# A change to a kernel

A Trainium2 kernel in Tile. Each change is traced through the code before it is run; then its result is given, and at the end why.

## The inputs

From the reference program:

~~~python
D_MODEL = 1024
BATCH = 1
SEQ = 2048
DEPTH = 1
DEC_BATCH = 8
DEC_SEQ = 1
PAST_LEN = 16384
PAGE_SIZE = 128
BRANCH_WIDTH = D_MODEL // 2
SSM_WIDTH = BRANCH_WIDTH
SSM_GROUP = 16
SSM_GROUPS = SSM_WIDTH // SSM_GROUP
SSM_STATE = 64
POOL_WIDTH = BRANCH_WIDTH
POOL_WINDOWS = (2, 4, 8, 16)
POOL_GROUPS = len(POOL_WINDOWS)
POOL_GROUP_WIDTH = POOL_WIDTH // POOL_GROUPS
POOL_HIST = max(POOL_WINDOWS) - 1
N_MEM = 256
MEM_HEADS = 4
MEM_HEAD_DIM = BRANCH_WIDTH // MEM_HEADS
MEM_WIDTH = MEM_HEADS * MEM_HEAD_DIM
N_BRANCH = 3
IN_WIDTH = SSM_WIDTH + POOL_WIDTH + MEM_WIDTH + N_BRANCH * D_MODEL
D_FF = -(-(8 * D_MODEL) // (3 * 256)) * 256
RMS_EPS = 1e-6
DT_MIN = 1e-3
DT_MAX = 1e-1
kernel_name = "hybrid_s5_pool_memxattn_step"
~~~

The reference program's inputs, by name, type and shape:

~~~text
x_prompt: float32 [1, 2048, 1024]
x_sample: float32 [8, 1, 1024]
mem_prompt: float32 [1, 256, 1024]
cache_mem_k: float32 [1, 8, 256, 4, 128]
cache_mem_v: float32 [1, 8, 256, 4, 128]
state_ssm_re: float32 [1, 8, 32, 64]
state_ssm_im: float32 [1, 8, 32, 64]
state_pool: float32 [1, 8, 15, 512]
g_mix_pre: float32 [1, 1024]
g_mix_post: float32 [1, 1024]
g_ffn_pre: float32 [1, 1024]
g_ffn_post: float32 [1, 1024]
g_mem: float32 [1, 1024]
w_in: float32 [1, 1024, 4608]
w_kv: float32 [1, 1024, 1024]
ssm_lam_re: float32 [1, 32, 64]
ssm_lam_im: float32 [1, 32, 64]
ssm_log_dt: float32 [1, 32]
ssm_b_re: float32 [1, 32, 64, 16]
ssm_b_im: float32 [1, 32, 64, 16]
ssm_c_re: float32 [1, 32, 16, 64]
ssm_c_im: float32 [1, 32, 16, 64]
ssm_d: float32 [1, 512]
ssm_w_glu: float32 [1, 512, 512]
ssm_b_glu: float32 [1, 512]
pool_w: float32 [1, 4, 128, 128]
pool_scale: float32 [1, 512]
w_branch_up: float32 [1, 3, 512, 1024]
w_out: float32 [1, 1024, 1024]
w_ffn_in: float32 [1, 1024, 5632]
w_ffn_out: float32 [1, 2816, 1024]
~~~

## The kernel

This version passes the check below. Parts that the changes do not touch are left out, as marked.

~~~python
import math
from contextlib import ExitStack
import numpy as np
import concourse.bass as bass
import concourse.bacc as bacc
import concourse.tile as tile
from concourse import mybir
from concourse.bass_utils import run_bass_kernel_spmd
from concourse.masks import make_identity
F32 = mybir.dt.float32
F32R = mybir.dt.float32r
I32 = mybir.dt.int32
# ... lines 13 to 15 left out
MUL, ADD, SUB = ALU.mult, ALU.add, ALU.subtract
P = 128
SEQ = 2048
DM = 1024
KD = DM // P
TQ = 512
NQ = SEQ // TQ
NCK = TQ // 4
NS = 8
QS = 1
BW = 512
NB = BW // P
DFF = 2816
NF = DFF // P
FCH = (6, 6, 5, 5)
FOFF = (0, 6, 12, 17)
NMEM = 256
NH = 4
W520 = TQ + NS
EPS = 1e-6
# ... lines 36 to 64 stand in the diff
        return NB * P
    if key[0] == "fo":
        return FCH[key[1]] * P
    return KD * P
def trunk(ctx, tc, nc, I, O):
    V, S, G, T = nc.vector, nc.scalar, nc.gpsimd, nc.tensor
    pool = ctx.enter_context(tc.tile_pool(name="sb", bufs=1))
# ... lines 72 to 79 stand in the diff
        return f"{tag}_{uid[0]}"
    def slot(tag, dt=F32):
        n = nm(tag)
        return pool.tile([P, SIZE.get(tag, W520)], dt, tag=tag, name=n, bufs=BUFS[tag])
    def small(shape, tag, bufs=1, dt=F32):
        n = nm(tag)
        return pool.tile(shape, dt, tag=tag, name=n, bufs=bufs)
    def psum():
        n = nm("pa")
        return psp.tile([P, 512], F32, tag="pa", name=n, bufs=6)
    def psum2():
        n = nm("pb")
        return psp.tile([P, 512], F32, tag="pb", name=n, bufs=2)
    def dram(shape, name):
        return drp.tile(shape, F32, tag=name, name=name, bufs=1)
    def f(ap):
        return ap.bitcast(F32)
    def split(dst_hi, dst_lo, src):
        S.activation(dst_hi, src, AF.Copy)
        V.tensor_tensor(dst_lo, src, f(dst_hi), SUB)
    def blocks(q):
        return [(0, 256), (256, 264)] if q == QS else [(0, 512)]
    def width(q):
        return W520 if q == QS else TQ
    ident = small([P, P], "ident")
    make_identity(nc, ident)
    ones = small([P, P], "ones")
# ... lines 107 to 109 left out
    g_pre, g_post, g_fpre, g_fpost, g_mem = (gv[:, i, :] for i in range(5))
# ... lines 111 to 117 left out
    carry = [small([P, 16], "carry_re"), small([P, 16], "carry_im")]
    for c in carry:
        V.memset(c, 0.0)
    d_kt = dram([P, NH * NMEM], "d_kt")
    d_v = dram([P, 2 * BW], "d_v")
    d_ops = dram([4, 7, P, 512], "d_ops")
# ... lines 124 to 132 stand in the diff
        n = _ncols(key)
        raw = slot("wr")
        if key[0] == "KT":
            src = d_kt
        elif key[0] == "V":
            src = d_v
        else:
            src = I["w_all"][_WIDX[key]]
        nc.sync.dma_start(raw[:, :n], src[:, :n])
        hi, lo = slot("wh", F32R), slot("wl", F32R)
        split(hi[:, :n], lo[:, :n], raw[:, :n])
        wstate["buf"][i] = (hi, lo)
    def wget(*key):
        i = wstate["cur"]
        assert seq[i] == key, (seq[i], key)
        while wstate["emit"] <= min(i + AHEAD, len(seq) - 1):
            w_emit(wstate["emit"])
            wstate["emit"] += 1
        wstate["cur"] += 1
        return wstate["buf"].pop(i)
    def mm3(out, wh, wl, rh, rl, start, stop):
        T.matmul(out, lhsT=wh, rhs=rh, start=start, stop=False)
        T.matmul(out, lhsT=wh, rhs=rl, start=False, stop=False)
        T.matmul(out, lhsT=wl, rhs=rh, start=False, stop=stop)
    def mmk(q, ps, w, act, off=0, first=True, last=True):
        hi, lo = w
        nk = len(act)
        bl = blocks(q)
        for k in range(nk):
            sl = slice(off + k * P, off + (k + 1) * P)
            st, sp = first and k == 0, last and k == nk - 1
            ah, al = act[k]
            for p_, (o, n) in zip(ps, bl):
                T.matmul(p_[:, :n], lhsT=hi[:, sl], rhs=ah[:, o:o + n], start=st, stop=False)
                T.matmul(p_[:, :n], lhsT=hi[:, sl], rhs=al[:, o:o + n], start=False, stop=False)
            for p_, (o, n) in zip(ps, bl):
                T.matmul(p_[:, :n], lhsT=lo[:, sl], rhs=ah[:, o:o + n], start=False, stop=sp)
    def pst(q):
# ... lines 171 to 196 stand in the diff
            xt = load_x(q, k)
            if k == 0:
                S.activation(st[:, :n], xt[:, :n], AF.Square)
            else:
# ... lines 201 to 209 stand in the diff
            V.scalar_tensor_tensor(t[:, :n], xt[:, :n], g_pre[:, k:k + 1], rb[:, :n], MUL, MUL)
# ... lines 211 to 217 stand in the diff
            nc.sync.dma_start(mt[i][:, :512], I["mem_t"][:, i, :])
        st, sq = slot("tmp"), slot("tmp")
        S.activation(st[:, :512], mt[0][:, :512], AF.Square)
        for i in range(1, 4):
            sq = slot("tmp")
# ... lines 223 to 225 left out
        rb = slot("rb")
# ... lines 227 to 250 left out
        for i in range(4):
            wh, wl = wget("wv", i)
# ... lines 253 to 260 left out
        for m in range(2):
            t = slot("tmp")
            S.activation(t[:, :BW], pv[m], AF.Copy)
# ... lines 264 to 270 stand in the diff
        V.scalar_tensor_tensor(r, k, -0.693359375, src, MUL, ADD)
        V.scalar_tensor_tensor(r, k, 2.12194440e-4, r, MUL, ADD)
        V.tensor_scalar(p, r, 1.0 / 5040.0, None, MUL)
        for c in (1.0 / 720, 1.0 / 120, 1.0 / 24, 1.0 / 6, 0.5, 1.0):
            V.scalar_tensor_tensor(p, p, c, r, ADD, MUL)
# ... lines 276 to 282 stand in the diff
        for bits in (5, 13, 21):
            c = math.floor(rest * 2.0 ** bits) / 2.0 ** bits
# ... lines 285 to 303 left out
    def s5_params():
        lam = small([P, 3, 16], "lam")
        nc.sync.dma_start(lam, I["lam"])
        lr, li, ld = (lam[:, i, :] for i in range(3))
# ... lines 308 to 314 stand in the diff
        V.tensor_tensor(th[:, 0, :], li, dt_, MUL)
        for m in range(1, 9):
            V.tensor_scalar(th[:, m, :], th[:, 0, :], float(2 ** m), None, MUL)
        mg = small([P, 2, 16], "mg")
# ... lines 319 to 354 left out
    def s5_operators(pre):
# ... lines 356 to 358 left out
        eye = small([P, 16], "eye")
        nc.sync.dma_start(eye, I["eye16"])
# ... lines 361 to 366 stand in the diff
            br_, bi_, cr_, ci_ = (pr[:, i] for i in range(4))
            wk = slot("tmp")
            wv = wk[:, :512].rearrange("p (w r c) -> p w r c", w=8, r=4)
            t0, t1, bbr, bbi = (wv[:, i] for i in range(4))
# ... lines 371 to 380 left out
            for k in range(1, 4):
                a_r, a_i = apow[k]
                V.tensor_tensor(t0, bbr, bc(a_r, g), MUL)
                V.tensor_tensor(t1, bbi, bc(a_i, g), MUL)
                V.tensor_tensor(Bv[0][:, :, 3 - k, :], t0, t1, SUB)
# ... lines 386 to 403 stand in the diff
            ps = psum2()
# ... lines 405 to 410 left out
            dg = kt[:, 64:128].rearrange("p (r c) -> p r c", r=4)
# ... lines 412 to 419 stand in the diff
                    n = 16 * (t + 1)
# ... lines 421 to 426 stand in the diff
                a_r, a_i = apow[t + 1]
                V.tensor_tensor(t0, cr_, bc(a_r, g), MUL)
                V.tensor_tensor(t1, ci_, bc(a_i, g), MUL)
                V.tensor_tensor(Wv[0][:, :, t, :], t0, t1, SUB)
                V.tensor_tensor(t0, cr_, bc(a_i, g), MUL)
                V.tensor_tensor(t1, ci_, bc(a_r, g), MUL)
# ... lines 433 to 447 stand in the diff
            S3 = ts_[:, :512].rearrange("p (r n) -> p r n", r=4)
            sl4 = slice(4 * g, 4 * g + 4)
            V.tensor_copy(C3[:, :, 0], cs[:, 2, sl4])
            V.tensor_copy(S3[:, :, 0], sn[:, 2, sl4])
            for j in range(7):
                n = 1 << j
                cb = cs[:, 2 + j, sl4].unsqueeze(2).to_broadcast([P, 4, n])
                sb_ = sn[:, 2 + j, sl4].unsqueeze(2).to_broadcast([P, 4, n])
# ... lines 456 to 469 stand in the diff
        for i in range(4):
            wh, wl = wget("us", i)
            for kk in range(2):
                k = 2 * i + kk
                sl = slice(kk * BW, (kk + 1) * BW)
                hi, lo = h[k]
                st, sp = k == 0, k == KD - 1
                outs = [(ps[s], slice(s * P, (s + 1) * P)) for s in range(4)]
                if pss is not None:
                    outs.append((pss[:NS, :], slice(TQ, W520)))
                for o, cs_ in outs:
                    T.matmul(o, lhsT=hi[:, cs_], rhs=wh[:, sl], start=st, stop=False)
                    T.matmul(o, lhsT=hi[:, cs_], rhs=wl[:, sl], start=False, stop=False)
                    T.matmul(o, lhsT=lo[:, cs_], rhs=wh[:, sl], start=False, stop=sp)
        U = [slot("U") for _ in range(4)]
        for s in range(4):
            for g in range(4):
                dst = U[g][:, :512].rearrange("p (x s c) -> p x s c", x=8, s=4)[:, :, s, :]
                src = ps[s][:, g * P:(g + 1) * P].rearrange("p (x c) -> p x c", x=8)
                if g % 2:
                    S.activation(dst, src, AF.Copy)
                else:
# ... lines 492 to 514 stand in the diff
            for i in range(4):
# ... lines 516 to 521 stand in the diff
        V.tensor_tensor(t0, Sn, e[1], MUL)
# ... lines 523 to 546 stand in the diff
        for i in range(4):
            sl = slice(i * P, (i + 1) * P)
# ... lines 549 to 572 stand in the diff
            uv = u[:NS, :512].rearrange("p (x s c) -> p x s c", x=8, s=4)
            G.memset(u[:NS, :512], 0.0)
            V.tensor_copy(uv[:, :, s, :], us[:, g * P:(g + 1) * P].rearrange("p (x c) -> p x c", x=8))
            pu = psum2()
# ... lines 577 to 581 left out
        h0 = small([P, 2, 4, NS], "h0", 1)
# ... lines 583 to 588 left out
        ev = pe[:, :8 * NS].rearrange("p (c r b) -> p c r b", c=2, r=4)
        hn = small([P, 2, 4, NS], "hn", 1)
        tt_ = small([P, 2, 4, NS], "hnt", 1)
        gs = slice(4 * g, 4 * g + 4)
# ... lines 593 to 596 left out
        V.tensor_tensor(hn[:, 0], hn[:, 0], ev[:, 0], ADD)
        V.tensor_tensor(hn[:, 1], h0[:, 1], a_r, MUL)
        V.tensor_tensor(tt_[:, 1], h0[:, 0], a_i, MUL)
# ... lines 600 to 623 stand in the diff
        for i in range(2):
            w = wget("gl", i)
            for mi in range(2):
                m = 2 * i + mi
                ps = pst(q)
                mmk(q, ps, w, act, off=mi * NB * P)
                t = slot("tmp")
                for p_, sl in each(q, ps):
                    S.activation(t[:, sl], p_, AF.Sigmoid, bias=bglu[:, m:m + 1])
                V.tensor_tensor(t[:, :n], t[:, :n], yT[m][:, :n], MUL)
                hi, lo = slot("br", F32R), slot("br", F32R)
                split(hi[:, :n], lo[:, :n], t[:, :n])
                out.append((hi, lo))
        return out
    def pool_project(q, m, h):
        n = width(q)
        w = wget("up", m)
        ps = pst(q)
        mmk(q, ps, w, h)
        pbt = slot("tmp")
        pb = pbt[:, :528].rearrange("p (s c) -> p s c", s=4)
        for i, (p_, (o, nn)) in enumerate(zip(ps, blocks(q))):
# ... lines 646 to 669 left out
        pd = slot("tmp")
        V.scalar_tensor_tensor(pd[:, :TQ].rearrange("p (s c) -> p s c", s=4), A[:, :, 4:132], 1.0 / win,
                               pb[:, :, 4:132], MUL, SUB)
        if q == QS:
# ... lines 674 to 676 left out
            nc.sync.dma_start(O["sp"][:, m], hs[:, :, 1:16])
# ... lines 678 to 684 stand in the diff
        ps = pst(q)
        mmk(q, ps, w, [pd], off=m * P)
        hi, lo = slot("br", F32R), slot("br", F32R)
        sc = pscale[:, m:m + 1]
        for p_, sl in each(q, ps):
            S.activation(hi[:, sl], p_, AF.Copy, scale=sc)
            V.scalar_tensor_tensor(lo[:, sl], p_, sc, f(hi[:, sl]), MUL, SUB)
        return hi, lo
    def q_project(q, m, h, qs):
        w = wget("uq", m)
        ps = pst(q)
        mmk(q, ps, w, h)
        hi, lo = slot("br", F32R), slot("br", F32R)
        for p_, sl in each(q, ps):
            e = min(sl.stop, TQ)
            nn = e - sl.start
            S.activation(hi[:, sl.start:e], p_[:, :nn], AF.Copy)
            V.tensor_tensor(lo[:, sl.start:e], p_[:, :nn], f(hi[:, sl.start:e]), SUB)
# ... lines 703 to 713 stand in the diff
                ts_ = slice((2 * half + j) * P, (2 * half + j + 1) * P)
                o = ps[:, j * NMEM:(j + 1) * NMEM]
                T.matmul(o, lhsT=hi[:, ts_], rhs=KT[0][:, ks], start=True, stop=False)
# ... lines 717 to 722 left out
            for j in range(2):
                sl = slice(j * NMEM, (j + 1) * NMEM)
                S.activation(e[:, sl], ps[:, sl], AF.Exp, bias=mx[:, j:j + 1], scale=SCALE, accum_out=mx[:, 2 + j:3 + j])
            V.reciprocal(mx[:, 4:6], mx[:, 2:4])
# ... lines 727 to 736 stand in the diff
        for mt in range(2):
            vs = slice(mt * BW + m * P, mt * BW + (m + 1) * P)
            mm3(po, Vw[0][:, vs], Vw[1][:, vs], pT[2 * mt][:, :TQ], pT[2 * mt + 1][:, :TQ], mt == 0, mt == 1)
# ... lines 740 to 746 stand in the diff
        S.activation(qrow, pt[:NH * NS, :P], AF.Copy)
        nc.sync.dma_start(d_qs, qrow)
        sc = small([P, 2, NS, NH], "sc")
        qv = d_qs.rearrange("(h b) d -> b h d", b=NS)
        for b in range(NS):
            qb = slot("xr")
            nc.sync.dma_start(qb[:, :512].rearrange("p (h d) -> p h d", h=NH),
                              qv[b].unsqueeze(0).to_broadcast([P, NH, P]))
            for mt in range(2):
                kc = slot("xr")
# ... lines 757 to 762 stand in the diff
        mx = small([NH * NS, 4], "smx")
        V.tensor_reduce(mx[:, 0:1], pp[:NH * NS, :NMEM], AX, ALU.max)
        V.tensor_scalar(mx[:, 0:1], mx[:, 0:1], -SCALE, None, MUL)
        e = small([NH * NS, NMEM], "se_s")
        S.activation(e, pp[:NH * NS, :NMEM], AF.Exp, bias=mx[:, 0:1], scale=SCALE, accum_out=mx[:, 1:2])
# ... lines 768 to 773 stand in the diff
            for hp in range(2):
                pb = slot("xr")
                nc.sync.dma_start(pb[:, :512].rearrange("p (h m) -> p h m", h=2),
                                  dv[b, 2 * hp:2 * hp + 2].unsqueeze(0).to_broadcast([P, 2, NMEM]))
                vc = slot("xr")
# ... lines 779 to 842 stand in the diff
        for m in range(KD):
            w = wget("wo", m)
            ps = pst(q)
            mmk(q, ps, w, mg)
# ... lines 847 to 886 stand in the diff
            wa = wget("fa", fi)
            pa = pst(q)
            mmk(q, pa, wa, h2)
# ... lines 890 to 905 stand in the diff
            mmk(q, ps, w, ft)
            if c == 0:
                z.append(slot("acc"))
            for p_, sl in each(q, ps):
                if c == 0:
# ... lines 911 to 952 stand in the diff
_OUTS = {
    "y_t": (NQ, P, KD, TQ), "ys_t": (P, KD, NS), "hp": (P, 2, 16), "pp": (P, NB, 4, 4),
    "mk": (P, NH, NMEM), "mv": (P, 2, BW), "hs": (P, 2, 16, NS), "sp": (P, NB, NS, 15),
# ... lines 956 to 1025 left out
def kernel(**inputs):
    arrays = _pack({k: np.asarray(v) for k, v in inputs.items()})
    nc = bacc.Bacc("TRN2", target_bir_lowering=False, num_devices=1)
    I = {k: nc.dram_tensor("in_" + k, v.shape, F32, kind="ExternalInput").ap() for k, v in arrays.items()}
# ... lines 1030 to 1037 left out
    pp = o["pp"].transpose(3, 2, 1, 0).reshape(16, BW)[1:].reshape(1, 1, 15, BW)
    mk = o["mk"].transpose(2, 1, 0).reshape(1, 1, NMEM, NH, P)
    mv = o["mv"].reshape(P, 2, NH, P).transpose(1, 0, 2, 3).reshape(1, 1, NMEM, NH, P)
    hs = [o["hs"][:, i].reshape(2, 64, 16, NS).transpose(3, 2, 0, 1).reshape(1, NS, 32, 64) for i in range(2)]
    sp = o["sp"].transpose(2, 3, 1, 0).reshape(1, NS, 15, BW)
    return tuple(np.ascontiguousarray(v) for v in (y, ys, hp[0], hp[1], pp, mk, mv, hs[0], hs[1], sp))
~~~

## The check

Each version is built for the chip and then run in the instruction-level simulator with its race detector on. The run must end, and the outputs must be finite and agree with the reference within bounds. A version can fail by a data race, a semaphore race, a deadlock, NaN or inf, wrong values, a read of memory that it has not written, or a refusal by the build. The simulator fills memory that was never written with NaN and refuses most reads of bytes that still belong to an earlier tile. Tile gives a tile its slot at its first write; tiles of one tag take their slots in the order in which the code first writes them, while other ready work may be reordered; a deadlock over slots is found when the kernel is built.

## Change 1, to the kernel above

~~~diff
--- before.py
+++ after.py
@@ -36,29 +36,44 @@
 SCALE = P ** -0.5
 GELU_K = 2.0 * math.sqrt(2.0 / math.pi)
 MAGIC = 1.5 * 2.0 ** 23
-AHEAD = 2
+AHEAD = 4
+ORDER = ((1, 2, 0), (0, 1, 2), (0, 1, 2), (0, 1, 2))
 def _weight_plan():
-    setup = [("wk", h) for h in range(NH)] + [("wv", i) for i in range(4)]
-    main = [("us", i) for i in range(4)]
-    main += [("up", m) for m in range(NB)]
-    main.insert(8, ("pw",))
-    main += [("uq", 0), ("KT",), ("V",)] + [("uq", m) for m in range(1, NH)]
-    main += [("gl", i) for i in range(2)]
-    for b in range(3):
+    us = [("us", i) for i in range(4)]
+    glu = [("gl", i) for i in range(2)]
+    proj = [("uq", 0), ("uq", 1), ("KT",), ("V",), ("uq", 2), ("uq", 3)]
+    proj += [("up", m) for m in range(NB)] + [("pw",)]
+    def gates(b):
+        r = []
         for j in range(KD):
             if j % 2 == 0:
-                main.append(("ub", b, j // 2))
-            main.append(("gt", b, j))
-    main += [("wo", m) for m in range(KD)]
+                r.append(("ub", b, j // 2))
+            r.append(("gt", b, j))
+        return r
+    wo = [("wo", m) for m in range(KD)]
+    ffn = []
     for c in range(len(FCH)):
         for f in range(FOFF[c], FOFF[c] + FCH[c]):
-            main += [("fa", f), ("fb", f)]
+            ffn += [("fa", f), ("fb", f)]
         if c > 0:
-            main += [("fo", c - 1, m) for m in range(KD)]
-    main += [("fo", len(FCH) - 1, m) for m in range(KD)]
-    return setup, main
-_SETUP, _MAIN = _weight_plan()
-_STORED = [k for k in _SETUP + _MAIN if k[0] not in ("KT", "V")]
+            ffn += [("fo", c - 1, m) for m in range(KD)]
+    ffn += [("fo", len(FCH) - 1, m) for m in range(KD)]
+    seq = [("wk", h) for h in range(NH)] + [("wv", i) for i in range(4)] + us
+    for q in range(NQ):
+        if q > 0:
+            seq += glu
+        seq += proj
+        for b in ORDER[q]:
+            if q == 0 and b == 0:
+                seq += glu
+            seq += gates(b)
+        seq += wo
+        if q + 1 < NQ:
+            seq += us
+        seq += ffn
+    return seq
+_SEQ = _weight_plan()
+_STORED = [k for k in dict.fromkeys(_SEQ) if k[0] not in ("KT", "V")]
 _WIDX = {k: i for i, k in enumerate(_STORED)}
 def _ncols(key):
     if key[0] == "pw":
@@ -72,8 +87,8 @@
     psp = ctx.enter_context(tc.tile_pool(name="ps", bufs=1, space=bass.MemoryType.PSUM))
     drp = ctx.enter_context(tc.tile_pool(name="dr", bufs=1, space=bass.MemoryType.DRAM))
     uid = [0]
-    BUFS = {"h": 16, "br": 24, "acc": 8, "xr": 4, "U": 6, "G": 4, "PT": 4, "tmp": 6, "rb": 1,
-            "ops": 7, "wr": 2, "wh": 3, "wl": 3}
+    BUFS = {"h": 16, "br": 24, "acc": 8, "xr": 3, "U": 7, "G": 2, "PT": 4, "tmp": 7, "rb": 1, "rb2": 1,
+            "ops": 4, "wr": 2, "wh": 4, "wl": 4}
     SIZE = {"tmp": 528, "ops": 512, "G": 512, "wr": 1024, "wh": 1024, "wl": 1024}
     def nm(tag):
         uid[0] += 1
@@ -124,9 +139,18 @@
     d_x2 = dram([NQ, KD, P, W520], "d_x2")
     d_qs = dram([NH * NS, P], "d_qs")
     d_ps = dram([NH * NS, NMEM], "d_ps")
-    seq = list(_SETUP)
-    for _ in range(NQ):
-        seq += _MAIN
+    d_rb = dram([NQ, P, W520], "d_rb")
+    background = []
+    def step(n=1):
+        while n > 0 and background:
+            try:
+                next(background[0])
+                n -= 1
+            except StopIteration:
+                background.pop(0)
+    def flush():
+        step(1 << 30)
+    seq = _SEQ
     wstate = {"emit": 0, "cur": 0, "buf": {}}
     def w_emit(i):
         key = seq[i]
@@ -171,26 +195,40 @@
         return [psum() for _ in blocks(q)]
     def each(q, ps):
         return [(p_[:, :n], slice(o, o + n)) for p_, (o, n) in zip(ps, blocks(q))]
+    def rsqrt_core(d, v, n):
+        a = slot("tmp")[:, :n]
+        V.tensor_scalar(d.bitcast(I32), v.bitcast(I32), -0.5, float(0x5F3759DF), MUL, ADD)
+        V.tensor_scalar(v, v, -0.5, None, MUL)
+        for _ in range(3):
+            V.tensor_tensor(a, d, d, MUL)
+            V.tensor_tensor(a, a, v, MUL)
+            V.scalar_tensor_tensor(d, a, 1.5, d, ADD, MUL)
     def rsqrt_mean(dst, sums, bl):
         for o, n in bl:
             ps = psum2()
             T.matmul(ps[:, :n], lhsT=ones, rhs=sums[:, o:o + n], start=True, stop=True)
-            v, a = slot("tmp")[:, :n], slot("tmp")[:, :n]
+            v = slot("tmp")[:, :n]
+            V.tensor_scalar(v, ps[:, :n], 1.0 / DM, EPS, MUL, ADD)
+            rsqrt_core(dst[:, o:o + n], v, n)
+    def rsqrt_scaled(dst, sums, r, bl):
+        for o, n in bl:
+            ps = psum2()
+            T.matmul(ps[:, :n], lhsT=ones, rhs=sums[:, o:o + n], start=True, stop=True)
+            v = slot("tmp")[:, :n]
             d = dst[:, o:o + n]
-            V.tensor_scalar(v, ps[:, :n], 1.0 / DM, EPS, MUL, ADD)
-            V.tensor_scalar(d.bitcast(I32), v.bitcast(I32), -0.5, float(0x5F3759DF), MUL, ADD)
-            V.tensor_scalar(v, v, -0.5, None, MUL)
-            for _ in range(3):
-                V.tensor_tensor(a, d, d, MUL)
-                V.tensor_tensor(a, a, v, MUL)
-                V.scalar_tensor_tensor(d, a, 1.5, d, ADD, MUL)
+            rr = r[:, o:o + n]
+            V.tensor_tensor(v, rr, ps[:, :n], MUL)
+            V.tensor_tensor(v, v, rr, MUL)
+            V.tensor_scalar(v, v, 1.0 / DM, EPS, MUL, ADD)
+            rsqrt_core(d, v, n)
+            V.tensor_tensor(d, d, rr, MUL)
     def load_x(q, k):
         t = slot("xr")
         nc.sync.dma_start(t[:, :TQ], I["x_t"][q, :, k, :])
         if q == QS:
             nc.sync.dma_start(t[:, TQ:], I["xs_t"][:, k, :])
         return t
-    def norm_x(q):
+    def norm_stats(q):
         n = width(q)
         st = slot("tmp")
         for k in range(KD):
@@ -201,9 +239,16 @@
                 sq = slot("tmp")
                 S.activation(sq[:, :n], xt[:, :n], AF.Square)
                 G.tensor_tensor(st[:, :n], st[:, :n], sq[:, :n], ADD)
+            if k % 2:
+                yield
         rb = slot("rb")
         rsqrt_mean(rb, st, blocks(q))
-        h = []
+        nc.sync.dma_start(d_rb[q, :, :n], rb[:, :n])
+        yield
+    def norm_apply(q, h):
+        n = width(q)
+        rb = slot("rb")
+        nc.sync.dma_start(rb[:, :n], d_rb[q, :, :n])
         for k in range(KD):
             xt = load_x(q, k)
             t = slot("tmp")
@@ -211,7 +256,7 @@
             hi, lo = slot("h", F32R), slot("h", F32R)
             split(hi[:, :n], lo[:, :n], t[:, :n])
             h.append((hi, lo))
-        return h
+            yield
     def mem_kv():
         mt = [slot("br") for _ in range(4)]
         for i in range(4):
@@ -264,7 +309,7 @@
             nc.sync.dma_start(d_v[:, m * BW:(m + 1) * BW], t[:, :BW])
             nc.sync.dma_start(O["mv"][:, m, :], t[:, :BW])
     def exp_precise(dst, src, n):
-        k, r, p = (small([P, 144], "se", 3)[:, :n] for _ in range(3))
+        k, r, p = (slot("tmp")[:, :n] for _ in range(3))
         V.tensor_scalar(k, src, 1.0 / math.log(2.0), MAGIC, MUL, ADD)
         V.tensor_scalar(k, k, -MAGIC, None, ADD)
         V.tensor_scalar(k, k, -126.0, 127.0, ALU.max, ALU.min)
@@ -276,7 +321,7 @@
         V.tensor_scalar(k.bitcast(I32), k, float(2 ** 23), float(127 * 2 ** 23), MUL, ADD)
         V.scalar_tensor_tensor(dst, p, 1.0, k, ADD, MUL)
     def sincos(sn, cs, th, n):
-        k, h2, p = (small([P, 144], "se", 3)[:, :n] for _ in range(3))
+        k, h2, p = (slot("tmp")[:, :n] for _ in range(3))
         V.tensor_scalar(k, th, 1.0 / (2.0 * math.pi), MAGIC, MUL, ADD)
         V.tensor_scalar(k, k, -MAGIC, None, ADD)
         rest = 2.0 * math.pi
@@ -308,7 +353,7 @@
         w = small([P, 12, 16], "s5w")
         dt_, mag, den, fr, fi, t0, t1, zr = (w[:, i, :] for i in range(8))
         exp_precise(dt_, ld, 16)
-        th = small([P, 9, 16], "th")
+        th = slot("tmp")[:, :144].rearrange("p (a b) -> p a b", a=9)
         ex = small([P, 2, 16], "ex")
         V.tensor_tensor(ex[:, 0, :], lr, dt_, MUL)
         V.tensor_scalar(ex[:, 1, :], ex[:, 0, :], 4.0, None, MUL)
@@ -361,6 +406,7 @@
         def bc(a, g):
             return a[:, 4 * g:4 * g + 4].unsqueeze(2).to_broadcast([P, 4, 16])
         for g in range(4):
+            yield
             bt = slot("tmp")
             nc.sync.dma_start(bt[:, :256], I["bc_s5"][:, g, :])
             pr = bt[:, :256].rearrange("p (w r c) -> p w r c", w=4, r=4)
@@ -386,18 +432,19 @@
                 V.tensor_tensor(t0, bbi, bc(a_r, g), MUL)
                 V.tensor_tensor(t1, bbr, bc(a_i, g), MUL)
                 V.tensor_tensor(Bv[1][:, :, 3 - k, :], t0, t1, ADD)
-            BD = [slot("acc"), slot("acc")]
+            yield
+            BD = [slot("br"), slot("br")]
             for c in range(2):
                 bd = BD[c][:, :512].rearrange("p (r h s c) -> p r h (s c)", r=4, h=2, s=4)
-                V.memset(BD[c][:, :512], 0.0)
+                G.memset(BD[c][:, :512], 0.0)
                 bsrc = Bc[c][:, :256].rearrange("p (r x) -> p r x", r=4)
                 for h in range(2):
                     sl = slice(64 * h, 64 * h + 64)
-                    V.tensor_copy(bd[sl, :, h, :], bsrc[sl])
+                    S.activation(bd[sl, :, h, :], bsrc[sl], AF.Copy)
                 ps = psum2()
                 for i in range(4):
                     T.transpose(ps[:, i * P:(i + 1) * P], BD[c][:, i * P:(i + 1) * P], ident)
-                ev = slot("acc")
+                ev = slot("br")
                 S.activation(ev[:, :512], ps, AF.Copy)
                 nc.sync.dma_start(d_ops[g, c], ev[:, :512])
             V.tensor_scalar(t1, ci_, -1.0, None, MUL)
@@ -412,8 +459,8 @@
             V.tensor_tensor(dg, dpp[:, 4 * g:4 * g + 4].unsqueeze(2).to_broadcast([P, 4, 16]),
                             eye.unsqueeze(1).to_broadcast([P, 4, 16]), MUL)
             V.tensor_tensor(ktv, dg, ps[:, :64].rearrange("p (r c) -> p r c", r=4), ADD)
-            tp = slot("acc")
-            V.memset(tp[:, :512], 0.0)
+            tp = slot("br")
+            G.memset(tp[:, :512], 0.0)
             tpv = tp[:, :512].rearrange("p (r t h c) -> p r h t c", r=4, h=2, t=4)
             for h in range(2):
                 for t in range(4):
@@ -421,6 +468,7 @@
                     src = 64 * h + 16 * (3 - t)
                     nc.sync.dma_start(tpv[64 * h:64 * h + n, :, h, t, :], ktv[src:src + n])
             nc.sync.dma_start(d_ops[g, 2], tp[:, :512])
+            yield
             Wc = [slot("tmp"), slot("tmp")]
             Wv = [t[:, :256].rearrange("p (r s c) -> p r s c", r=4, s=4) for t in Wc]
             for t in range(4):
@@ -433,15 +481,16 @@
                 V.tensor_tensor(t0, t0, t1, ADD)
                 V.tensor_scalar(Wv[1][:, :, t, :], t0, -1.0, None, MUL)
             for c in range(2):
-                wd = slot("acc")
-                V.memset(wd[:, :512], 0.0)
+                wd = slot("br")
+                G.memset(wd[:, :512], 0.0)
                 wdv = wd[:, :512].rearrange("p (r t h c) -> p r h t c", r=4, h=2, t=4)
                 wsrc = Wc[c][:, :256].rearrange("p (r t c) -> p r t c", r=4, t=4)
                 for h in range(2):
                     sl = slice(64 * h, 64 * h + 64)
-                    V.tensor_copy(wdv[sl, :, h, :], wsrc[sl])
+                    S.activation(wdv[sl, :, h], wsrc[sl], AF.Copy)
                 nc.sync.dma_start(d_ops[g, 3 + c], wd[:, :512])
-            tc_, ts_ = slot("acc"), slot("acc")
+            yield
+            tc_, ts_ = slot("br"), slot("br")
             u0 = slot("tmp")
             u1 = slot("tmp")
             C3 = tc_[:, :512].rearrange("p (r n) -> p r n", r=4)
@@ -456,14 +505,15 @@
                 a0 = u0[:, :4 * n].rearrange("p (r n) -> p r n", r=4)
                 a1 = u1[:, :4 * n].rearrange("p (r n) -> p r n", r=4)
                 cl, sl_ = C3[:, :, 0:n], S3[:, :, 0:n]
-                V.tensor_tensor(a0, cl, cb, MUL)
-                V.tensor_tensor(a1, sl_, sb_, MUL)
-                V.tensor_tensor(C3[:, :, n:2 * n], a0, a1, SUB)
-                V.tensor_tensor(a0, sl_, cb, MUL)
-                V.tensor_tensor(a1, cl, sb_, MUL)
-                V.tensor_tensor(S3[:, :, n:2 * n], a0, a1, ADD)
+                G.tensor_tensor(a0, cl, cb, MUL)
+                G.tensor_tensor(a1, sl_, sb_, MUL)
+                G.tensor_tensor(C3[:, :, n:2 * n], a0, a1, SUB)
+                G.tensor_tensor(a0, sl_, cb, MUL)
+                G.tensor_tensor(a1, cl, sb_, MUL)
+                G.tensor_tensor(S3[:, :, n:2 * n], a0, a1, ADD)
             nc.sync.dma_start(d_ops[g, 5], tc_[:, :512])
             nc.sync.dma_start(d_ops[g, 6], ts_[:, :512])
+            yield "done"
     def ssm_project(q, h):
         ps = [psum() for _ in range(4)]
         pss = psum2() if q == QS else None
@@ -492,23 +542,21 @@
                     V.tensor_copy(dst, src)
         us = None
         if pss is not None:
-            us = small([NS, BW], "us")
+            us = slot("U")[:NS, :BW]
             S.activation(us, pss[:NS, :], AF.Copy)
         return U, us
-    def s5_group(q, g, U, us):
-        ops = []
-        for i in range(7):
+    def s5_group(q, g, U, us, out):
+        def op(i):
             t = slot("ops")
             nc.sync.dma_start(t, d_ops[g, i])
-            ops.append(t)
-        Bre, Bim, Tp, Wre, Wim, Cs, Sn = ops
+            return t
+        Bre, Bim = op(0), op(1)
         pu = psum2()
         for i in range(4):
             T.transpose(pu[:, i * P:(i + 1) * P], U[:, i * P:(i + 1) * P], ident)
         Ut = slot("U")
         S.activation(Ut[:, :512], pu, AF.Copy)
-        Gr, Gi = slot("G"), slot("G")
-        gr, gi = Gr[:, :512], Gi[:, :512]
+        yield
         e = []
         for B in (Bre, Bim):
             pe = psum2()
@@ -516,6 +564,11 @@
                 sl = slice(i * P, (i + 1) * P)
                 T.matmul(pe[:, sl], lhsT=B[:, sl], rhs=Ut[:, sl], start=True, stop=True)
             e.append(pe)
+        if q == QS:
+            samp = sample_state(g, us, Bre, Bim)
+        Cs, Sn = op(5), op(6)
+        Gr, Gi = slot("G"), slot("G")
+        gr, gi = Gr[:, :512], Gi[:, :512]
         t0, t1 = slot("tmp")[:, :512], slot("tmp")[:, :512]
         V.tensor_tensor(gr, Cs, e[0], MUL)
         V.tensor_tensor(t1, Sn, e[0], MUL)
@@ -523,24 +576,28 @@
         V.tensor_tensor(gi, Cs, e[1], MUL)
         G.tensor_tensor(gr, gr, t0, ADD)
         G.tensor_tensor(gi, gi, t1, SUB)
+        yield
         for i in range(4):
             r = 4 * g + i
             sl = slice(i * P, (i + 1) * P)
             dec = r4[:, r:r + 1].to_broadcast([P, P])
             V.tensor_tensor_scan(gr[:, sl], dec, gr[:, sl], carry[0][:, r:r + 1], MUL, ADD)
             V.tensor_tensor_scan(gi[:, sl], dec, gi[:, sl], carry[1][:, r:r + 1], MUL, ADD)
+        yield
         t2, t3 = slot("tmp")[:, :512], slot("tmp")[:, :512]
         t0, t1 = slot("tmp")[:, :512], slot("tmp")[:, :512]
         V.tensor_tensor(t0, gr, Cs, MUL)
         V.tensor_tensor(t1, gi, Sn, MUL)
         V.tensor_tensor(t2, gr, Sn, MUL)
         V.tensor_tensor(t3, gi, Cs, MUL)
+        yield
         v3 = lambda a: a.rearrange("p (r n) -> p r n", r=4)
         gs = slice(4 * g, 4 * g + 4)
-        for dst, a, b, op, cy in ((gr, t0, t1, SUB, carry[0]), (gi, t2, t3, ADD, carry[1])):
+        for dst, a, b, o, cy in ((gr, t0, t1, SUB, carry[0]), (gi, t2, t3, ADD, carry[1])):
             V.tensor_copy(v3(dst)[:, :, 0], cy[:, gs])
-            V.tensor_tensor(v3(dst)[:, :, 1:P], v3(a)[:, :, 0:P - 1], v3(b)[:, :, 0:P - 1], op)
-            V.tensor_tensor(cy[:, gs], v3(a)[:, :, P - 1], v3(b)[:, :, P - 1], op)
+            V.tensor_tensor(v3(dst)[:, :, 1:P], v3(a)[:, :, 0:P - 1], v3(b)[:, :, 0:P - 1], o)
+            V.tensor_tensor(cy[:, gs], v3(a)[:, :, P - 1], v3(b)[:, :, P - 1], o)
+        Tp, Wre, Wim = op(2), op(3), op(4)
         py = psum2()
         pyv = py.rearrange("p (t r x) -> p r t x", t=4, r=4)
         t3d = lambda a: a.rearrange("p (t x) -> p t x", t=4)
@@ -549,24 +606,31 @@
             T.matmul(pyv[:, i], lhsT=Ut[:, sl], rhs=t3d(Tp[:, sl]), start=True, stop=False)
             T.matmul(pyv[:, i], lhsT=gr[:, sl], rhs=t3d(Wre[:, sl]), start=False, stop=False)
             T.matmul(pyv[:, i], lhsT=gi[:, sl], rhs=t3d(Wim[:, sl]), start=False, stop=True)
-        def gelu(dst, src):
-            S.activation(dst, src, AF.Square)
-            V.tensor_scalar(dst, dst, 0.044715, 1.0, MUL, ADD)
-            V.tensor_tensor(dst, dst, src, MUL)
-            S.activation(dst, dst, AF.Sigmoid, scale=GELU_K)
-            V.tensor_tensor(dst, dst, src, MUL)
+        yield
         y = slot("tmp")[:, :512]
         gelu(y, py)
+        if q == QS:
+            ysT = sample_out(g, samp, Tp, Wre, Wim)
+        yield
         pt = psum2()
         for t in range(4):
             T.transpose(pt[:, t * P:(t + 1) * P], y[:, t * P:(t + 1) * P], ident)
         yT = slot("U")
         S.activation(yT[:, :TQ], pt, AF.Copy)
         if q == QS:
-            s5_sample(g, us, ops, yT, gelu)
-        return yT
-    def s5_sample(g, us, ops, yT, gelu):
-        Bre, Bim, Tp, Wre, Wim, Cs, Sn = ops
+            V.tensor_copy(yT[:, TQ:W520], ysT)
+        out.append(yT)
+        yield
+    def s5(q, U, us, out):
+        for g in range(4):
+            yield from s5_group(q, g, U[g], us, out)
+    def gelu(dst, src):
+        S.activation(dst, src, AF.Square)
+        V.tensor_scalar(dst, dst, 0.044715, 1.0, MUL, ADD)
+        V.tensor_tensor(dst, dst, src, MUL)
+        S.activation(dst, dst, AF.Sigmoid, scale=GELU_K)
+        V.tensor_tensor(dst, dst, src, MUL)
+    def sample_state(g, us, Bre, Bim):
         ut = []
         for s in (0, 3):
             u = slot("tmp")
@@ -600,24 +664,28 @@
         V.tensor_tensor(hn[:, 1], hn[:, 1], tt_[:, 1], ADD)
         V.tensor_tensor(hn[:, 1], hn[:, 1], ev[:, 1], ADD)
         nc.sync.dma_start(O["hs"][:, :, 4 * g:4 * g + 4, :], hn)
+        return ut[0], h0
+    def sample_out(g, samp, Tp, Wre, Wim):
+        ut, h0 = samp
         py = psum2()
         for i in range(4):
             sl = slice(i * 32, (i + 1) * 32)
-            def first(w):
-                return w[:, i * P:i * P + 32]
-            T.matmul(py[:NS, sl], lhsT=ut[0][:, i, :], rhs=first(Tp), start=True, stop=False)
-            T.matmul(py[:NS, sl], lhsT=h0[:, 0, i, :], rhs=first(Wre), start=False, stop=False)
-            T.matmul(py[:NS, sl], lhsT=h0[:, 1, i, :], rhs=first(Wim), start=False, stop=True)
+            t0 = slice(i * P, i * P + 32)
+            T.matmul(py[:NS, sl], lhsT=ut[:, i, :], rhs=Tp[:, t0], start=True, stop=False)
+            T.matmul(py[:NS, sl], lhsT=h0[:, 0, i, :], rhs=Wre[:, t0], start=False, stop=False)
+            T.matmul(py[:NS, sl], lhsT=h0[:, 1, i, :], rhs=Wim[:, t0], start=False, stop=True)
         ys = small([NS, P], "ys", 1)
         gelu(ys, py[:NS, :P])
         pt = psum2()
         T.transpose(pt[:, :NS], ys, ident[:NS, :NS])
-        V.tensor_copy(yT[:, TQ:W520], pt[:, :NS])
+        ysT = small([P, NS], "ysT", 1)
+        V.tensor_copy(ysT, pt[:, :NS])
+        return ysT
     def glu(q, yT):
         n = width(q)
         act = []
         for m in range(NB):
-            hi, lo = slot("acc", F32R), slot("acc", F32R)
+            hi, lo = slot("br", F32R), slot("br", F32R)
             split(hi[:, :n], lo[:, :n], yT[m][:, :n])
             act.append((hi, lo))
         out = []
@@ -678,7 +746,7 @@
             sm = small([P, NS], "sm", 2)
             V.tensor_reduce(sm, hs[:, :, 16 - win:16], AX, ADD)
             V.scalar_tensor_tensor(pd[:, TQ:W520], sm, 1.0 / win, hs[:, :, 15], MUL, SUB)
-        hi, lo = slot("PT", F32R), slot("PT", F32R)
+        hi, lo = slot("br", F32R), slot("br", F32R)
         split(hi[:, :n], lo[:, :n], pd[:, :n])
         return hi, lo
     def pool_mix(q, m, pd, w):
@@ -703,11 +771,10 @@
         if q == QS:
             V.tensor_copy(qs[:, m, :], ps[-1][:, 256:264])
         return hi, lo
-    def attend(q, m, qt, KT, Vw, os_):
+    def scores(q, m, qt, KT):
         hi, lo = qt
         ks = slice(m * NMEM, (m + 1) * NMEM)
-        pT = [slot("PT", F32R) for _ in range(4)]
-        pp = [psum2() for _ in range(2)]
+        es = []
         for half in range(2):
             ps = psum()
             for j in range(2):
@@ -727,10 +794,17 @@
             for j in range(2):
                 sl = slice(j * NMEM, (j + 1) * NMEM)
                 V.tensor_scalar(e[:, sl], e[:, sl], mx[:, 4 + j:5 + j], None, MUL)
+            es.append(e)
+        return es
+    def attend(q, m, es, Vw):
+        pp = [psum2() for _ in range(2)]
+        for half in range(2):
             for j in range(2):
                 s = 2 * half + j
                 for mt in range(2):
-                    T.transpose(pp[mt][:, s * P:(s + 1) * P], e[:, j * NMEM + mt * P:j * NMEM + (mt + 1) * P], ident)
+                    T.transpose(pp[mt][:, s * P:(s + 1) * P],
+                                es[half][:, j * NMEM + mt * P:j * NMEM + (mt + 1) * P], ident)
+        pT = [slot("PT", F32R) for _ in range(4)]
         for mt in range(2):
             split(pT[2 * mt][:, :TQ], pT[2 * mt + 1][:, :TQ], pp[mt])
         po = psum()
@@ -740,7 +814,7 @@
         oh, ol = slot("br", F32R), slot("br", F32R)
         split(oh[:, :TQ], ol[:, :TQ], po)
         return oh, ol
-    def sample_attention(qs):
+    def sample_attention(qs, o_mem):
         pt = psum2()
         T.transpose(pt[:NH * NS, :P], qs.rearrange("p h b -> p (h b)"), ident)
         qrow = small([NH * NS, P], "qrow")
@@ -757,6 +831,7 @@
                 nc.sync.dma_start(kc[:, :512], I["ck"][b, mt])
                 G.tensor_tensor(kc[:, :512], kc[:, :512], qb[:, :512], MUL)
                 V.tensor_reduce(sc[:, mt, b, :], kc[:, :512].rearrange("p (h d) -> p h d", h=NH), AX, ADD)
+                yield
         pp = psum2()
         for mt in range(2):
             T.transpose(pp[:NH * NS, mt * P:(mt + 1) * P], sc[:, mt].rearrange("p b h -> p (b h)"), ident)
@@ -768,6 +843,7 @@
         V.reciprocal(mx[:, 2:3], mx[:, 1:2])
         V.tensor_scalar(e, e, mx[:, 2:3], None, MUL)
         nc.sync.dma_start(d_ps, e)
+        yield
         os_ = small([P, NS, NH], "os")
         dv = d_ps.rearrange("(b h) m -> b h m", b=NS)
         for b in range(NS):
@@ -779,64 +855,68 @@
                 nc.sync.dma_start(vc[:, :512], I["cv_t"][:, b, hp])
                 G.tensor_tensor(vc[:, :512], vc[:, :512], pb[:, :512], MUL)
                 V.tensor_reduce(os_[:, b, 2 * hp:2 * hp + 2], vc[:, :512].rearrange("p (h m) -> p h m", h=2), AX, ADD)
-        return os_
-    def branches(q, h):
-        U, us = ssm_project(q, h)
-        if q == 0:
-            s5_operators(s5_params())
-        yT, pds = [], []
-        for i in range(4):
-            yT.append(s5_group(q, i, U[i], us))
-        pool_pd = []
-        o_pool = []
-        for m in range(NB):
-            pool_pd.append(pool_project(q, m, h))
+                yield
+        for m in range(NH):
+            hi, lo = o_mem[m]
+            split(hi[:, TQ:W520], lo[:, TQ:W520], os_[:, :, m])
+        yield
+    def projections(q, h, br):
+        qs = small([P, NH, NS], "qs") if q == QS else None
+        o_mem, pd, es, qt = [], [], {}, []
+        qt.append(q_project(q, 0, h, qs))
+        step()
+        qt.append(q_project(q, 1, h, qs))
+        KT = wget("KT")
+        es[0] = scores(q, 0, qt[0], KT)
+        Vw = wget("V")
+        step()
+        qt.append(q_project(q, 2, h, qs))
+        o_mem.append(attend(q, 0, es[0], Vw))
+        es[1] = scores(q, 1, qt[1], KT)
+        step()
+        qt.append(q_project(q, 3, h, qs))
+        o_mem.append(attend(q, 1, es[1], Vw))
+        es[2] = scores(q, 2, qt[2], KT)
+        step()
+        pd.append(pool_project(q, 0, h))
+        o_mem.append(attend(q, 2, es[2], Vw))
+        es[3] = scores(q, 3, qt[3], KT)
+        step()
+        pd.append(pool_project(q, 1, h))
+        o_mem.append(attend(q, 3, es[3], Vw))
+        step()
+        for m in (2, 3):
+            pd.append(pool_project(q, m, h))
+            step()
         w = wget("pw")
-        for m in range(NB):
-            o_pool.append(pool_mix(q, m, pool_pd[m], w))
-        qs = small([P, NH, NS], "qs") if q == QS else None
-        o_mem = []
-        qt = [q_project(q, 0, h, qs)]
-        KT = wget("KT")
-        Vw = wget("V")
-        for m in range(NH):
-            if m > 0:
-                qt.append(q_project(q, m, h, qs))
-            o_mem.append(attend(q, m, qt[m], KT, Vw, None))
+        br[1] = [pool_mix(q, m, pd[m], w) for m in range(NB)]
+        br[2] = o_mem
         if q == QS:
-            os_ = sample_attention(qs)
-            for m in range(NH):
-                hi, lo = o_mem[m]
-                split(hi[:, TQ:W520], lo[:, TQ:W520], os_[:, :, m])
-        o_ssm = glu(q, yT)
-        return [o_ssm, o_pool, o_mem]
-    def merge(q, h, br):
+            background.append(sample_attention(qs, o_mem))
+    def gates(q, b, first, last, h, ob, acc, out):
         n = width(q)
-        acc = [None] * KD
-        out = []
-        for b in range(3):
-            wub = None
-            for j in range(KD):
-                if j % 2 == 0:
-                    wub = wget("ub", b, j // 2)
-                wg = wget("gt", b, j)
-                pg = pst(q)
-                mmk(q, pg, wg, h)
-                pu = pst(q)
-                mmk(q, pu, wub, br[b], off=(j % 2) * NB * P)
-                if b == 0:
-                    acc[j] = slot("acc")
-                t = slot("tmp")
-                for (g_, sl), (u_, _) in zip(each(q, pg), each(q, pu)):
-                    S.activation(t[:, sl], g_, AF.Sigmoid)
-                    V.tensor_tensor(acc[j][:, sl] if b == 0 else t[:, sl], t[:, sl], u_, MUL)
-                if b > 0:
-                    (G if b == 1 else V).tensor_tensor(acc[j][:, :n], acc[j][:, :n], t[:, :n], ADD)
-                if b == 2:
-                    hi, lo = slot("br", F32R), slot("br", F32R)
-                    split(hi[:, :n], lo[:, :n], acc[j][:, :n])
-                    out.append((hi, lo))
-        return out
+        wub = None
+        for j in range(KD):
+            if j % 2 == 0:
+                wub = wget("ub", b, j // 2)
+            wg = wget("gt", b, j)
+            pg = pst(q)
+            mmk(q, pg, wg, h)
+            pu = pst(q)
+            mmk(q, pu, wub, ob, off=(j % 2) * NB * P)
+            if first:
+                acc.append(slot("acc"))
+            t = acc[j] if first else slot("tmp")
+            for (g_, sl), (u_, _) in zip(each(q, pg), each(q, pu)):
+                S.activation(t[:, sl], g_, AF.Sigmoid)
+                V.tensor_tensor(t[:, sl], t[:, sl], u_, MUL)
+            if not first:
+                (V if last else G).tensor_tensor(acc[j][:, :n], acc[j][:, :n], t[:, :n], ADD)
+            if last:
+                hi, lo = slot("br", F32R), slot("br", F32R)
+                split(hi[:, :n], lo[:, :n], acc[j][:, :n])
+                out.append((hi, lo))
+            step()
     def out_project(q, mg):
         n = width(q)
         z, st = [], slot("tmp")
@@ -847,40 +927,38 @@
             zt = slot("acc")
             sq = st if m == 0 else slot("tmp")
             for p_, sl in each(q, ps):
-                V.tensor_copy(zt[:, sl], p_)
                 S.activation(sq[:, sl], p_, AF.Square)
+                S.activation(zt[:, sl], p_, AF.Copy, scale=g_post[:, m:m + 1])
             if m > 0:
                 V.tensor_tensor(st[:, :n], st[:, :n], sq[:, :n], ADD)
             z.append(zt)
+            step()
         return z, st
     def residual(q, z, st):
         n = width(q)
         rb = slot("rb")
         rsqrt_mean(rb, st, blocks(q))
         st2 = slot("tmp")
+        h2 = []
         for k in range(KD):
             xt = load_x(q, k)
-            t = slot("tmp")
-            V.tensor_tensor(t[:, :n], z[k][:, :n], rb[:, :n], MUL)
-            V.scalar_tensor_tensor(z[k][:, :n], t[:, :n], g_post[:, k:k + 1], xt[:, :n], MUL, ADD)
-            nc.sync.dma_start(d_x2[q, k, :, :n], z[k][:, :n])
-            if k == 0:
-                S.activation(st2[:, :n], z[k][:, :n], AF.Square)
-            else:
-                sq = slot("tmp")
-                S.activation(sq[:, :n], z[k][:, :n], AF.Square)
-                V.tensor_tensor(st2[:, :n], st2[:, :n], sq[:, :n], ADD)
-        rb2 = slot("rb")
+            zk = z[k][:, :n]
+            V.tensor_tensor(zk, zk, rb[:, :n], MUL)
+            V.tensor_tensor(zk, zk, xt[:, :n], ADD)
+            nc.sync.dma_start(d_x2[q, k, :, :n], zk)
+            hi, lo = slot("h", F32R), slot("h", F32R)
+            gk = g_fpre[:, k:k + 1]
+            S.activation(hi[:, :n], zk, AF.Copy, scale=gk)
+            V.scalar_tensor_tensor(lo[:, :n], zk, gk, f(hi[:, :n]), MUL, SUB)
+            h2.append((hi, lo))
+            sq = st2 if k == 0 else slot("tmp")
+            S.activation(sq[:, :n], zk, AF.Square)
+            if k > 0:
+                G.tensor_tensor(st2[:, :n], st2[:, :n], sq[:, :n], ADD)
+        rb2 = slot("rb2")
         rsqrt_mean(rb2, st2, blocks(q))
-        h2 = []
-        for k in range(KD):
-            t = slot("tmp")
-            V.scalar_tensor_tensor(t[:, :n], z[k][:, :n], g_fpre[:, k:k + 1], rb2[:, :n], MUL, MUL)
-            hi, lo = slot("h", F32R), slot("h", F32R)
-            split(hi[:, :n], lo[:, :n], t[:, :n])
-            h2.append((hi, lo))
-        return h2
-    def ffn_in(q, c, h2):
+        return h2, rb2
+    def ffn_in(q, c, h2, rb2):
         n = width(q)
         out = []
         for fi in range(FOFF[c], FOFF[c] + FCH[c]):
@@ -890,16 +968,21 @@
             wb = wget("fb", fi)
             pb = pst(q)
             mmk(q, pb, wb, h2)
-            t = slot("tmp")
-            for (a_, sl), (b_, _) in zip(each(q, pa), each(q, pb)):
-                S.activation(t[:, sl], a_, AF.Sigmoid)
-                V.tensor_tensor(t[:, sl], t[:, sl], a_, MUL)
+            t, sg = slot("tmp"), slot("tmp")
+            for a_, sl in each(q, pa):
+                V.tensor_tensor(t[:, sl], rb2[:, sl], a_, MUL)
+            S.activation(sg[:, :n], t[:, :n], AF.Sigmoid)
+            G.tensor_tensor(t[:, :n], t[:, :n], sg[:, :n], MUL)
+            for b_, sl in each(q, pb):
                 V.tensor_tensor(t[:, sl], t[:, sl], b_, MUL)
             hi, lo = slot("br", F32R), slot("br", F32R)
             split(hi[:, :n], lo[:, :n], t[:, :n])
             out.append((hi, lo))
+            step()
         return out
-    def ffn_out(q, c, ft, z):
+    def ffn_out(q, c, ft, z, last):
+        n = width(q)
+        st = slot("tmp") if last else None
         for m in range(KD):
             w = wget("fo", c, m)
             ps = pst(q)
@@ -911,42 +994,90 @@
                     S.activation(z[m][:, sl], p_, AF.Copy)
                 else:
                     V.tensor_tensor(z[m][:, sl], z[m][:, sl], p_, ADD)
-    def finish(q, z):
+            if last:
+                sq = st if m == 0 else slot("tmp")
+                S.activation(sq[:, :n], z[m][:, :n], AF.Square)
+                if m > 0:
+                    V.tensor_tensor(st[:, :n], st[:, :n], sq[:, :n], ADD)
+            if m % 2:
+                step()
+        return st
+    def finish(q, z, st, rb2):
         n = width(q)
-        st = slot("tmp")
-        for k in range(KD):
-            sq = st if k == 0 else slot("tmp")
-            S.activation(sq[:, :n], z[k][:, :n], AF.Square)
-            if k > 0:
-                G.tensor_tensor(st[:, :n], st[:, :n], sq[:, :n], ADD)
         rb = slot("rb")
-        rsqrt_mean(rb, st, blocks(q))
+        rsqrt_scaled(rb, st, rb2, blocks(q))
+        yield
         for k in range(KD):
             xt = slot("xr")
             nc.sync.dma_start(xt[:, :n], d_x2[q, k, :, :n])
-            t = slot("tmp")
-            V.tensor_tensor(t[:, :n], z[k][:, :n], rb[:, :n], MUL)
-            V.scalar_tensor_tensor(z[k][:, :n], t[:, :n], g_fpost[:, k:k + 1], xt[:, :n], MUL, ADD)
+            zk = z[k][:, :n]
+            V.scalar_tensor_tensor(zk, zk, g_fpost[:, k:k + 1], rb[:, :n], MUL, MUL)
+            V.tensor_tensor(zk, zk, xt[:, :n], ADD)
             nc.sync.dma_start(O["y_t"][q, :, k, :], z[k][:, :TQ])
             if q == QS:
                 nc.sync.dma_start(O["ys_t"][:, k, :], z[k][:, TQ:W520])
+            yield
+    def run(*gens):
+        for gen in gens:
+            for _ in gen:
+                pass
+    def s5_first(U, yT):
+        pre = s5_params()
+        yield
+        ops = s5_operators(pre)
+        for g in range(4):
+            for mark in ops:
+                yield
+                if mark == "done":
+                    break
+            yield from s5_group(0, g, U[g], None, yT)
     mem_kv()
-    h = norm_x(0)
+    run(norm_stats(0))
+    h = []
+    run(norm_apply(0, h))
+    yT = []
+    U, us = ssm_project(0, h)
+    background.append(s5_first(U, yT))
     for q in range(NQ):
-        br = branches(q, h)
-        mg = merge(q, h, br)
+        br = [None] * 3
+        if q > 0:
+            br[0] = glu(q, yT)
+        projections(q, h, br)
+        acc, mg = [], []
+        for i, b in enumerate(ORDER[q]):
+            if b == 0 and q == 0:
+                flush()
+                br[0] = glu(q, yT)
+            if b == 2 and q == QS:
+                flush()
+            if i == 1 and q + 1 < NQ:
+                background.append(norm_stats(q + 1))
+            gates(q, b, i == 0, i == 2, h, br[b], acc, mg)
+        flush()
+        h = []
+        if q + 1 < NQ:
+            background.append(norm_apply(q + 1, h))
         z, st = out_project(q, mg)
-        h2 = residual(q, z, st)
+        flush()
+        h2, rb2 = residual(q, z, st)
+        if q + 1 < NQ:
+            U, us = ssm_project(q + 1, h)
+            yT = []
+            background.append(s5(q + 1, U, us, yT))
         z = []
-        prev = ffn_in(q, 0, h2)
+        prev = ffn_in(q, 0, h2, rb2)
         for c in range(1, len(FCH)):
-            cur = ffn_in(q, c, h2)
-            ffn_out(q, c - 1, prev, z)
+            cur = ffn_in(q, c, h2, rb2)
+            ffn_out(q, c - 1, prev, z, False)
             prev = cur
+        flush()
         if q + 1 < NQ:
-            h = norm_x(q + 1)
-        ffn_out(q, len(FCH) - 1, prev, z)
-        finish(q, z)
+            h = []
+            background.append(norm_apply(q + 1, h))
+        st = ffn_out(q, len(FCH) - 1, prev, z, True)
+        flush()
+        background.append(finish(q, z, st, rb2))
+    flush()
     nc.sync.dma_start(O["hp"][:, 0, :], carry[0])
     nc.sync.dma_start(O["hp"][:, 1, :], carry[1])
     nc.sync.dma_start(O["pp"], hist)
~~~

### Trace

1. Hunks in order.
- `AHEAD` 2→4; `ORDER`; one flat `_SEQ`.
- `BUFS`: xr 3, U 7, G 2, tmp 7, rb2 1, ops 4, wh/wl 4.
- DRAM `d_rb`; `background`, `step`, `flush`.
- `rsqrt_core`, `rsqrt_scaled`; `norm_stats` writes `d_rb`, `norm_apply` reads it and fills `h`.
- `exp_precise`, `sincos`, `th` move to tmp.
- `s5_operators`: yields, acc→br, memsets and recurrences to GpSimd, copies to ScalarE.
- `us` moves to U; `s5_group` loads ops in three batches; `sample_state`, `sample_out`, `ysT`.
- `glu` acc→br; `pool_project` PT→br; `scores` split from `attend`.
- `sample_attention` yields; `projections`, `gates`.
- `out_project`, `residual`, `ffn_in`, `ffn_out`, `finish`: scaling moved.
- New main loop.

2. Weight order. The code asks for wk, wv, us; then for q=0 uq0, uq1, KT, V, uq2, uq3, up0..3, pw, gates 1, gates 2, glu, gates 0, wo, us, ffn. For q>0 glu comes first, and q=3 has no us. `_weight_plan` lists the same, so the assert in `wget` holds. Is `d_kt` read early? KT is index 14, emitted at `wget` of index 10 (us 2); V is index 15. `mem_kv` ends after index 7, so the producer comes first.

3. wh/wl: `wget(i)` emits i+4, five tiles on 4 slots. The split of i+4 waits for a slot that the matmuls of an earlier weight free, and those need nothing from i+4. KT lives to `scores(q, 3, ...)`, V to `attend(q, 3, ...)`. Meanwhile uq2, uq3, up0, up1 pass in order through the other two slots. No cycle forms.

4. SBUF per partition. Before: 63×2080 + 4×2048 + 6×2112 + 7×2048 + 8×4096 = 199008. After: 64×2080 + 2×2048 + 7×2112 + 4×2048 + 10×4096 = 201152, up 2144. Removed smalls: `se` 3×576, `th` 576, `us` 2048 = 4352; `ysT` adds 32. Net 2176 bytes less than the kernel that built.

5. br, 24 slots. For q>0: o_ssm 8 + o_mem 8 + pd 8 = 24 once the four `qt` pairs are read by `scores`. `pool_mix` m=0 writes `hi` only after `mmk(q, ps, w, [pd], ...)`, the last reader of pd[0], so it takes those two slots; m=1..3 likewise. Last gates: 8 branch tiles + 16 `out` = 24. FFN: `prev` 12 + `cur` 12 = 24. At q=0 `BD`, `ev`, `tp`, `wd`, `tc_`, `ts_` end within one step, and o_ssm does not exist yet. Exact, but it fits.

6. h, 16 slots. `norm_apply(q + 1, h)` fills all 16 during `out_project`. `residual` then allocates 16 more, while their freeing readers, the matmuls of `ssm_project(q + 1, h)`, come later in the code. Is this a cycle? `ssm_project` needs the us weights (free after wo), 4 pa banks, and at q+1=1 `pss`, whose pb turn follows the `rb2` matmul. That matmul reads `st2`, built from `S.activation(sq[:, :n], zk, AF.Square)` and GpSimd adds, none touching h. `xt` is freed by the add into `zk`. So the blocked `hi` writes are passed by ready work, `pss` gets its bank, h drains, and `h2` follows.

7. pb, 2 banks, and ops, 4 slots, at q=1. `e[0]`, `e[1]` hold both banks when `sample_state` asks for `pu`. Their readers need `Cs`, `Sn` (with `Bre`, `Bim`: 4 of 4), `Gr`, `Gi` (2 of 2, freed by the previous group's `py` matmuls) and `t0`, `t1` (with two `u`: 4 of 7 tmp). All can be had, so `e` drains and `pu` proceeds. `Tp`, `Wre`, `Wim` take slots freed after `t0..t3`. The lines that define `ut` are left out.

8. `py` lives across a yield. Does `attend` want both pb banks then? At q=0 `projections` has 8 steps: 1 runs `s5_params`, 2–6 the operators of g=0, 7–8 the first parts of the group. The last `attend` precedes step 6. Later `py` yields fall in `gates` or the FFN, which use `pst` (pa) only, or in the `flush()` before `glu` at q=0.

9. tmp, 7 slots. After step 3 at q=0: `bt`, `wk`, and the `Bc` pair give 4, plus two `es` if `e` is tmp (allocation left out) = 6. In `pool_project(0, 0)` only `bt`, `wk` must stay; the transposes of `attend` free `es[2]`. In the FFN: four s5 tiles + `t`, `sg` = 6, and the reader after the yield needs no new tmp. U: at g=3, three `yT`, `U[3]`, `us`, `Ut` = 6 of 7. xr: `qb` + `kc` = 2 of 3.

10. acc and rb. `finish(q)` has 9 yields against 8 steps, so z[7] is still live at `gates` j=0, which needs one slot; z[0] is free, and the step after j=0 emits k=7. rb order: `finish`, `norm_stats`, `norm_apply`, `residual`, `norm_apply`; the background queue is first-in first-out and the flushes end each user before the next. `rb2` is read in the first step of `finish`, long before the next `residual`.

11. Written before read. `d_rb[q, :, :n]` is written and read with the same `width(q)`; `norm_stats(q + 1)` is flushed before `norm_apply`. Columns 512:520 of o_mem are written by `sample_attention`, finished by `if b == 2 and q == QS: flush()`. `yT[:, TQ:W520]` comes from `ysT`. `d_ops[g]` is complete at "done" before `s5_group(0, g, ...)`. `yT` has four entries at `glu` through the preceding flush.

12. Operands. The Trainium skill, PSUM — Partial Sum Buffer, bars GpSimd from PSUM and allows VectorE one PSUM tensor input. The new GpSimd operands (`BD`, `C3`, `cb`, `t`, `sg`, `st2`) are SBUF. `V.tensor_tensor(v, rr, ps[:, :n], MUL)` and `V.tensor_tensor(t[:, sl], rb2[:, sl], a_, MUL)` have one PSUM input each. The GpSimd recurrences read the partitions they wrote. Both reads of `p_` in `out_project` are on ScalarE, so no two readers share the bank.

13. Values. `zt` = p·g_post, `st` from raw p, `zk` = zt·rb + x: unchanged. `h2` = x2·g without r = `rb2`. Then `t` = r·a, silu of it, times raw b, so z = z_true/r per token. `rsqrt_scaled` forms r²·sum/DM + EPS, takes the inverse root and multiplies by r, giving z·r·rsqrt(mean z_true²). Gate sums only change order.

14. No fault follows from the printed lines. The riskiest places are the h turnover of step 6, closed because `st2` depends on `zk` alone, and the exact ops count of step 7, closed by `"ops": 4`. A slot deadlock at build is the remaining risk; the forecast is a pass.

Verdict before the run: it passes the check (chance of passing: 69 in 100).

### Result

The version passed the check.

## Why change 1 passed

A near version deadlocked:

~~~text
DeadlockException: Deadlock detected!
Tile h0_1047_5393 (needed by I-5394, InstDMACopy from kernel.py::647) is waiting for a slot of tag 'h0' of pool 'sb' (bufs=1); all of that tag's slots are held by h0_926_4734.
Tile hs_1628_8472 (needed by I-8473, InstDMACopy from kernel.py::743) is waiting for a slot of tag 'hs' of pool 'sb' (bufs=1); all of that tag's slots are held by hs_1599_8326.
Tile xr_624_3276 (needed by I-3277, InstDMACopy from kernel.py::227) is waiting for a slot of tag 'xr' of pool 'sb' (bufs=3); all of that tag's slots are held by xr_619_3260, xr_620_3264, xr_622_3270.
[cut]
~~~

From that version to this one:

~~~diff
--- before.py
+++ after.py
@@ -747,5 +747,5 @@
             V.tensor_reduce(sm, hs[:, :, 16 - win:16], AX, ADD)
             V.scalar_tensor_tensor(pd[:, TQ:W520], sm, 1.0 / win, hs[:, :, 15], MUL, SUB)
-        hi, lo = slot("PT", F32R), slot("PT", F32R)
+        hi, lo = slot("br", F32R), slot("br", F32R)
         split(hi[:, :n], lo[:, :n], pd[:, :n])
         return hi, lo
~~~

The tightest place is the four `pd` pairs, which live until `pool_mix`, now that `projections` puts `attend` between them. The line `hi, lo = slot("br", F32R), slot("br", F32R)` in `pool_project` keeps them out of PT, whose 4 slots then serve `pT` alone. In br they fit: for q>0, o_ssm 8 + o_mem 8 + pd 8 = 24, and `pool_mix` writes `hi` after the last read of `pd[m]`.

In the near version `pd[0]` and `pd[1]` hold all 4 PT slots when `attend(q, 3, es[3], Vw)` needs `pT`. Only the matmuls of `pool_mix` free them, and those write a pa tile. By the rule stated with the check, tiles of one tag are first written in code order, so that tile follows `po = psum()` of the same `attend`, whose first matmul reads `pT[0]`. That is a cycle.

The printed message names only h0, hs and xr and is cut. Those waits are likely downstream of the PT cycle, which is read from the code. The original kernel also used PT for `pd`, but every `pool_mix` came before any `attend`, so no `po` stood ahead of them. The chip: not run.

The trace in hindsight. Step 5 decided it by counting `pd` in br, 24 of 24; PT itself was never counted, and step 14 ranked other places riskier. One phrase of step 7 is false: "`Tp`, `Wre`, `Wim` take slots freed after `t0..t3`". `Tp` and `Wre` can take the slots of `Bre` and `Bim`; only `Wim` must wait for `Cs` or `Sn`. The sums of step 4 (199008, 201152, net 2176 less) and the yield counts of steps 8 and 10 recount as given. Steps 2, 7 and 9 rested on left-out lines (the `d_kt` writes, `ut`, `e`, `Bc`). The pass settles the slot-deadlock doubt over h, ops, pb and tmp for this build.

To carry over. When a change interleaves two stages that share a pool tag, count the long-lived tiles that hold its slots at each new allocation. Then check whether the instruction that frees them first writes a tile of another tag (PSUM included) that comes later in code order than a tile the blocked stage must write.
